# A change to a kernel

A Trainium2 kernel in Tile. Each change is traced through the code before it is run; then its result is given, and at the end why.

## The inputs

From the reference program:

~~~python
D_MODEL = 2048
BATCH = 1
SEQ = 1024
DEPTH = 2
D_MIX = D_MODEL
EPS = 1e-6
SWA_HEAD_DIM = 64
SWA_HEADS = D_MIX // 2 // SWA_HEAD_DIM
SWA_KV_HEADS = 4
SWA_GROUP = SWA_HEADS // SWA_KV_HEADS
SWA_WIDTH = SWA_HEADS * SWA_HEAD_DIM
SWA_KV_WIDTH = SWA_KV_HEADS * SWA_HEAD_DIM
WINDOW = 128
ROT_DIM = SWA_HEAD_DIM // 4
ROPE_THETA = 500000.0
SG_WIDTH = D_MIX // 4
SG_GROUPS = 8
SG_GROUP_DIM = SG_WIDTH // SG_GROUPS
SG_CHUNK = 128
GLA_HEADS = 4
GLA_WIDTH = D_MIX // 4
GLA_DV = GLA_WIDTH // GLA_HEADS
GLA_DK = GLA_DV // 2
GLA_KEY_WIDTH = GLA_HEADS * GLA_DK
GLA_GATE_RANK = 16
GLA_GATE_TAU = 16.0
GLA_CHUNK = 64
IN_SIZES = (SWA_WIDTH, SWA_KV_WIDTH, SWA_KV_WIDTH,
            SG_WIDTH, SG_WIDTH,
            GLA_KEY_WIDTH, GLA_KEY_WIDTH, GLA_WIDTH,
            GLA_GATE_RANK,
            D_MIX)
IN_PROJ_WIDTH = SWA_WIDTH + 2 * SWA_KV_WIDTH + 2 * SG_WIDTH + 2 * GLA_KEY_WIDTH + GLA_WIDTH + GLA_GATE_RANK + D_MIX
_drawn_inputs = setup_inputs
def setup_inputs(seed: int = 0) -> dict:
    key = jax.random.key(seed)
    ks = jax.random.split(key, 17)
    nrm = jax.random.normal
    f32 = jnp.float32
    x = nrm(ks[0], (BATCH, SEQ, D_MODEL), f32)
    c = nrm(ks[1], (BATCH, D_MODEL), f32)
    positions = jax.random.randint(ks[2], (BATCH, 1), 0, 4096, dtype=jnp.int32) + jnp.arange(SEQ, dtype=jnp.int32)[None, :]
    w_mod = nrm(ks[3], (DEPTH, D_MODEL, 3 * D_MODEL), f32) * (0.5 * D_MODEL ** -0.5)
    b_mod = 0.01 * nrm(ks[4], (DEPTH, 3 * D_MODEL), f32)
    g_pre = 1.0 + 0.05 * nrm(ks[5], (DEPTH, D_MODEL), f32)
    g_post = 1.0 + 0.05 * nrm(ks[6], (DEPTH, D_MODEL), f32)
    w_in = nrm(ks[7], (DEPTH, D_MODEL, IN_PROJ_WIDTH), f32) * (D_MODEL ** -0.5)
    w_out = nrm(ks[8], (DEPTH, D_MIX, D_MODEL), f32) * (D_MIX ** -0.5)
    swa_sinks = 0.5 * nrm(ks[9], (DEPTH, SWA_HEADS), f32)
    sg_w = nrm(ks[10], (DEPTH, SG_GROUPS, SG_CHUNK, SG_CHUNK), f32) * (SG_CHUNK ** -0.5)
    sg_b = 1.0 + 0.1 * nrm(ks[11], (DEPTH, SG_GROUPS, SG_CHUNK), f32)
    sg_ln_g = 1.0 + 0.05 * nrm(ks[12], (DEPTH, SG_WIDTH), f32)
    sg_ln_b = 0.02 * nrm(ks[13], (DEPTH, SG_WIDTH), f32)
    gla_w_gate_up = nrm(ks[14], (DEPTH, GLA_GATE_RANK, GLA_KEY_WIDTH), f32) * (GLA_GATE_RANK ** -0.5)
    gla_b_gate = 0.1 * nrm(ks[15], (DEPTH, GLA_KEY_WIDTH), f32)
    gla_norm_g = 1.0 + 0.05 * nrm(ks[16], (DEPTH, GLA_DV), f32)
    return {'x': x, 'c': c, 'positions': positions, 'w_mod': w_mod, 'b_mod': b_mod,
            'g_pre': g_pre, 'g_post': g_post, 'w_in': w_in, 'w_out': w_out, 'swa_sinks': swa_sinks,
            'sg_w': sg_w, 'sg_b': sg_b, 'sg_ln_g': sg_ln_g, 'sg_ln_b': sg_ln_b,
            'gla_w_gate_up': gla_w_gate_up, 'gla_b_gate': gla_b_gate, 'gla_norm_g': gla_norm_g}
def setup_inputs(seed=0):
    import zlib
    import numpy as np
    out = dict(_drawn_inputs(seed))
    spreads = {}
    factors = {'b_mod': 3.028,
     'g_post': 2.672,
     'swa_sinks': 8.0,
     'sg_b': 2.753,
     'sg_ln_g': 7.894,
     'sg_ln_b': 33.546,
     'gla_b_gate': 3.668,
     'gla_norm_g': 3.72}
    for name, (base, spread) in spreads.items():
        noise = np.random.default_rng([zlib.crc32(name.encode()), seed]).standard_normal(out[name].shape)
        drawn = base * np.exp(spread * noise) if base else spread * noise
        out[name] = __import__('jax').numpy.asarray(drawn.astype(out[name].dtype))
    for name, factor in factors.items():
        out[name] = (out[name] * factor).astype(out[name].dtype)
    return out
~~~

## The kernel

This version passes the check below. Parts that the changes do not touch are left out, as marked.

~~~python
from collections import deque
from contextlib import ExitStack
import concourse.bass as bass
import concourse.tile as tile
from concourse import mybir
from concourse.masks import make_identity
from concourse._compat import with_exitstack
F32 = mybir.dt.float32
F32R = mybir.dt.float32r
BF16 = mybir.dt.bfloat16
I32 = mybir.dt.int32
U8 = mybir.dt.uint8
AF = mybir.ActivationFunctionType
ALU = mybir.AluOpType
AX = mybir.AxisListType
PSUM = bass.MemoryType.PSUM
DRAM = bass.MemoryType.DRAM
P = 128
D = 2048
SEQ = 1024
DEPTH = 2
NH = 2
H = SEQ // NH
NT = H // P
NK = D // P
KC = 2
EPS = 1e-6
GROUPS = ("kcq", "q0", "cv", "q1", "zc", "sv", "su", "zb", "za0", "za1")
LAG = {"s": (3, 4), "e": 14, "t": (3, 5)}
GELU_C = 0.7978845608028654
CAP = -640.0
PRIO = 300
WM0 = 9
@with_exitstack
def hybrid_kernel(ctx: ExitStack, tc: tile.TileContext, a, y_out):
    nc = tc.nc
    const = ctx.enter_context(tc.tile_pool(name="const", bufs=1))
    dram = ctx.enter_context(tc.tile_pool(name="dram", bufs=1, space=DRAM))
    act_p = ctx.enter_context(tc.tile_pool(name="act", bufs=16))
    wraw_p = ctx.enter_context(tc.tile_pool(name="wraw", bufs=2))
    whl_p = ctx.enter_context(tc.tile_pool(name="whl", bufs=3))
    t2_p = ctx.enter_context(tc.tile_pool(name="t2", bufs=4))
    sm = ctx.enter_context(tc.tile_pool(name="sm", bufs=2))
    pj = ctx.enter_context(tc.tile_pool(name="pj", bufs=6, space=PSUM))
    mx = ctx.enter_context(tc.tile_pool(name="mx", bufs=2, space=PSUM))
    pools = {}
    V, S, G, PE = nc.vector, nc.scalar, nc.gpsimd, nc.tensor
    def load(out, in_):
        nc.sync.dma_start(out=out, in_=in_)
    def urgent():
        return tc.high_priority(offset=PRIO)
    clock = [0]
    lanes = {}
    def start(name, gen):
        lanes.setdefault(name, [deque(), None, 0])[0].append(gen)
    def step(lane):
        if lane[1] is None:
            if not lane[0]:
                return False
            lane[1] = lane[0].popleft()
        try:
            lane[2] = clock[0] + next(lane[1])
        except StopIteration:
            lane[1] = None
            lane[2] = clock[0]
        return True
    def tick():
        clock[0] += 1
        for lane in lanes.values():
            while (lane[1] is not None or lane[0]) and lane[2] <= clock[0]:
                step(lane)
    def drain(name, until=lambda: False):
        lane = lanes.get(name)
        while lane is not None and not until() and step(lane):
            pass
    def hold(shape=(P, 512), dt=F32):
        return pools["hold"].tile(list(shape), dt, tag="hold", name="hold")
    def t2(shape=(P, 512), dt=F32):
        return t2_p.tile(list(shape), dt, tag="t2", name="t2")
    def junk_tile():
        return sm.tile([P, 512], BF16, tag="junk", name="junk", bufs=1)
    def io_tile():
        return pools["q"].tile([P, 512], F32, tag="q", name="q")
    def mxt():
        return mx.tile([P, 512], F32, tag="mx", name="mx")
    def pjt():
        return pj.tile([P, 512], F32, tag="pj", name="pj")
    def col(n, name):
        return sm.tile([P, n], F32, tag=name, name=name)
    ident = const.tile([P, P], F32, name="ident")
    make_identity(nc, ident)
    ones = const.tile([P, P], F32, name="ones")
    V.memset(ones, 1.0)
    amask = const.tile([P, 2, P], F32, name="amask")
    pmask = const.tile([P, P], U8, name="pmask")
    gmask = const.tile([P, 3, P], U8, name="gmask")
    fcol = const.tile([P, 2], F32, name="fcol")
    load(fcol, a["k_fcol"])
    def rsqrt(out, src, n):
        i = sm.tile([P, n], I32, tag="rq_i", name="rq_i")
        V.tensor_scalar(i, src.bitcast(I32), 1, None, ALU.logical_shift_right)
        V.tensor_scalar(i, i, -1.0, 1597463007.0, ALU.mult, ALU.add)
        yv = i.bitcast(F32)
        for it in range(3):
            w = sm.tile([P, n], F32, tag="rq_w", name="rq_w")
            V.tensor_tensor(w, yv, yv, ALU.mult)
            V.scalar_tensor_tensor(w, w, -0.5, src, ALU.mult, ALU.mult)
            dst = out if it == 2 else sm.tile([P, n], F32, tag="rq_y", name="rq_y")
            V.scalar_tensor_tensor(dst, w, 1.5, yv, ALU.add, ALU.mult)
            yv = dst
    craw = const.tile([P, NK], F32, name="craw")
    load(craw, a["c"])
    sc = const.tile([P, NK], F32, name="sc")
    S.activation(sc, craw, AF.Tanh, scale=0.5)
    V.scalar_tensor_tensor(sc, sc, 1.0, craw, ALU.add, ALU.mult)
    V.tensor_scalar(sc, sc, 0.5, None, ALU.mult)
    cs_d = [[dram.tile([P, H], F32, name=f"cs{h}_{k}") for k in range(2)] for h in range(NH)]
    def rope_tables(h):
        two_pi = 6.283185307179586
        c1 = 6.28125
        c2 = 0.00193500518798828125
        c3 = two_pi - c1 - c2
        magic = 12582912.0
        ang = t2((P, H))
        pi_ = ang.bitcast(I32)
        load(pi_, a["positions"][0:1, h * H:(h + 1) * H].broadcast_to([P, H]))
        V.tensor_copy(ang, pi_)
        V.tensor_scalar(ang, ang, fcol[:, 0:1], None, ALU.mult)
        yield 2
        for k in range(2):
            n = t2((P, H))
            V.tensor_scalar(n, ang, 1.0 / two_pi, 0.25 if k == 0 else 0.0, ALU.mult, ALU.add)
            V.tensor_scalar(n, n, magic, None, ALU.add)
            V.tensor_scalar(n, n, magic, None, ALU.subtract)
            yield 2
            r = t2((P, H))
            V.scalar_tensor_tensor(r, n, -c1, ang, ALU.mult, ALU.add)
            V.scalar_tensor_tensor(r, n, -c2, r, ALU.mult, ALU.add)
            V.scalar_tensor_tensor(r, n, -c3, r, ALU.mult, ALU.add)
            yield 2
            if k == 0:
                V.tensor_scalar(r, r, two_pi / 4, None, ALU.add)
            V.tensor_scalar(r, r, 3.1415925, -3.1415925, ALU.min, ALU.max)
            if k == 1:
                V.tensor_scalar(r, r, fcol[:, 1:2], None, ALU.mult)
            yield 3
            S.activation(r, r, AF.Sin)
            load(cs_d[h][k], r)
            yield 3
    acol = [const.tile([P, NK], F32, name=f"acol{l}") for l in range(DEPTH)]
    bcol = [const.tile([P, NK], F32, name=f"bcol{l}") for l in range(DEPTH)]
    mb = [const.tile([P, 2, NK], F32, name=f"mb{l}") for l in range(DEPTH)]
    gpc = [const.tile([P, NK], F32, name=f"gpc{l}") for l in range(DEPTH)]
    gate_d = [[dram.tile([P, 512], F32, name=f"gate{l}_{n}") for n in range(4)] for l in range(DEPTH)]
    def mod_columns(l, c, acc, partials):
        tp = mxt()
        if partials == P:
            for s in range(4):
                PE.matmul(tp[:, s:s + 1], lhsT=acc[:, s * P:(s + 1) * P], rhs=ones[:, 0:1], start=True, stop=True)
            m = tp[:, 0:4]
        else:
            for s in range(4):
                PE.transpose(tp[:, s * P:(s + 1) * P], acc[:, s * P:(s + 1) * P], ident)
            m = col(4, "mod_m")
            V.tensor_reduce(m, tp.rearrange("p (s r i) -> p s r i", s=4, i=32)[:, :, :, 0], AX.X, ALU.add)
        m = m.rearrange("p (k s) -> p k s", k=2)
        j = slice(2 * c, 2 * c + 2)
        V.tensor_tensor(bcol[l][:, j], m[:, :, 0], mb[l][:, 0, j], ALU.add)
        t = col(2, "mod_t")
        V.tensor_tensor(t, m[:, :, 1], mb[l][:, 1, j], ALU.add)
        V.scalar_tensor_tensor(acol[l][:, j], t, 1.0, gpc[l][:, j], ALU.add, ALU.mult)
    done = set()
    def mod_chunk(l, c):
        acc = pools["ma"].tile([P, 512], F32, tag="ma", name="ma")
        ws = []
        def fetch(k):
            w = pools["wm"].tile([P, 512], F32, tag="wm", name="wm")
            load(w, a["w_mod"][l, c, :, k])
            ws.append(w)
# ... lines 180 to 191 left out
        else:
# ... lines 193 to 200 left out
            V.tensor_tensor(acc, acc, gp, ALU.mult)
            load(gate_d[l][n], acc)
        done.add((l, c))
        yield 2
    rstd = {}
    xsrc = {}
    x1_d = [[dram.tile([4, P, NT, P], F32, name=f"x1_{h}_{n}") for n in range(4)] for h in range(NH)]
    def x_tile(l, h, j):
        return a["x"][h, j] if l == 0 else x1_d[h][j // 4][j % 4]
    def x_row(l, h, n, t):
        src = a["x"][h, 4 * n:4 * n + 4] if l == 0 else x1_d[h][n]
        return src[:, :, t].rearrange("j p c -> p j c")
    def x_stats(h, tile_of):
        ss = sm.tile([P, NT, NK], F32, tag="xss", name="xss", bufs=1)
        for j in range(NK):
            xt = tile_of()
            load(xt, x_tile(0, h, j))
            for t in range(NT):
                junk = junk_tile()
                S.activation(junk[:, 0:P], xt[:, t], AF.Square, accum_out=ss[:, t, j:j + 1])
            yield 4
        finish_stats(0, h, ss)
    def finish_stats(l, h, ss):
        tot = col(NT, "xtot")
        V.tensor_reduce(tot, ss, AX.X, ALU.add)
        V.tensor_scalar(tot, tot, 1.0 / D, EPS, ALU.mult, ALU.add)
        r = const.tile([P, NT], F32, name=f"rstd{l}_{h}")
        rsqrt(r, tot, NT)
        rstd[l, h] = r
    def split(v):
        s = act_p.tile([P, 2, 512], F32R, tag="act", name="act")
        S.copy(s[:, 0], v)
        V.tensor_tensor(s[:, 1], v, s[:, 0].bitcast(F32), ALU.subtract)
        return s
    def h_scale(l, h, xt, eng=V):
        eng.tensor_tensor(xt, xt, rstd[l, h].unsqueeze(2).broadcast_to([P, NT, P]), ALU.mult)
    def h_fill(l, h, j, xt):
        pt = mxt()
        for t in range(NT):
            PE.transpose(pt[:, t * P:(t + 1) * P], xt[:, t], ident)
        v = t2()
        V.tensor_scalar(v, pt, acol[l][:, j:j + 1], bcol[l][:, j:j + 1], ALU.mult, ALU.add)
        return split(v)
    def h_filler_x(h, slots):
        xs = []
        def fetch():
            if len(xs) < NK:
                xt = io_tile()
                load(xt, a["x_f"][len(xs)])
                xs.append(xt)
        for _ in range(3):
            fetch()
        r = hold()
        with urgent():
            diag = t2((P, NT, P))
            for t in range(NT):
                V.tensor_scalar(diag[:, t], ident, rstd[0, h][:, t:t + 1], None, ALU.mult)
            ps = mxt()
            PE.matmul(ps, lhsT=ones, rhs=diag.rearrange("p t c -> p (t c)"), start=True, stop=True)
            S.copy(r, ps)
        def on_k(k):
            with urgent():
                fetch()
                xt = xs[k]
                V.scalar_tensor_tensor(xt, xt, acol[0][:, k:k + 1], r, ALU.mult, ALU.mult)
                b = bcol[0][:, k:k + 1]
                s = act_p.tile([P, 2, 512], F32R, tag="act", name="act")
                S.activation(s[:, 0], xt, AF.Identity, bias=b)
                V.scalar_tensor_tensor(s[:, 1], xt, b, s[:, 0].bitcast(F32), ALU.add, ALU.subtract)
                slots.append(s)
        return on_k
    def h_filler(l, h, slots):
        xs = []
        def fetch():
            if len(xs) < NK:
                xt = io_tile().rearrange("p (t c) -> p t c", t=NT)
                load(xt, x_tile(l, h, len(xs)))
                xs.append(xt)
        for _ in range(3):
            fetch()
        h_scale(l, h, xs[0])
        def on_k(k):
            with urgent():
                fetch()
                if k + 1 < NK:
                    h_scale(l, h, xs[k + 1])
                slots.append(h_fill(l, h, k, xs[k]))
        return on_k
    wsrc = []
# ... lines 290 to 293 left out
    def w_load():
        if wat[0] < len(wsrc):
            src, cols = wsrc[wat[0]]
            wat[0] += 1
            if deep and wat[0] % 2:
                raw = pools["pt"].tile([P, KC, cols], F32, tag="PT", name="wraw2")
            else:
                raw = wraw_p.tile([P, KC, cols], F32, tag="wraw", name="wraw")
            load(raw, src)
            raws.append(raw)
    def w_split():
        if raws:
            raw = raws.popleft()
            hl = whl_p.tile([P, 2] + list(raw.shape[1:]), F32R, tag="whl", name="whl")
            S.copy(hl[:, 0], raw)
            V.tensor_tensor(hl[:, 1], raw, hl[:, 0].bitcast(F32), ALU.subtract)
            ready.append(hl)
            w_load()
    def w_take():
        with urgent():
            w_split()
        return ready.popleft()
    def mm_f(ps, hl, k2, m, slot, k):
        c = slice(m * P, (m + 1) * P)
        whi, wlo = hl[:, 0, k2, c], hl[:, 1, k2, c]
        PE.matmul(ps, lhsT=whi, rhs=slot[:, 0], start=(k == 0), stop=False)
        PE.matmul(ps, lhsT=whi, rhs=slot[:, 1], start=False, stop=False)
        PE.matmul(ps, lhsT=wlo, rhs=slot[:, 0], start=False, stop=(k == NK - 1))
    def mm_t(ps, hl, k2, t, slot, k):
        c = slice(t * P, (t + 1) * P)
        whi, wlo = hl[:, 0, k2], hl[:, 1, k2]
        PE.matmul(ps, lhsT=slot[:, 0, c], rhs=whi, start=(k == 0), stop=False)
        PE.matmul(ps, lhsT=slot[:, 0, c], rhs=wlo, start=False, stop=False)
        PE.matmul(ps, lhsT=slot[:, 1, c], rhs=whi, start=False, stop=(k == NK - 1))
    def group(mm, which, cols, slots, on_k=None):
        ps = [pjt()[:, 0:cols] for _ in which]
        for kc in range(NK // KC):
            hl = w_take()
            for k2 in range(KC):
                k = kc * KC + k2
                for m, w in enumerate(which):
                    mm(ps[m], hl, k2, w, slots[k], k)
                    tick()
                if on_k is not None:
                    on_k(k)
        return ps
    def proj_f(cols, slots, on_k=None):
        return group(mm_f, range(cols // P), 512, slots, on_k)
    def proj_t(cols, slots, on_k=None, toks=range(NT)):
        return group(mm_t, toks, cols, slots, on_k)
    swap = [i + 8 if i < 8 else i - 8 if i < 16 else i for i in range(32)]
    def att():
        return pools["at"].tile([P, 512], F32, tag="at", name="at")
    def rope(dst, raw, cst):
        sh = att()
        V.stream_shuffle(sh, raw, swap)
        V.tensor_tensor(dst, raw, cst[0], ALU.mult)
        V.tensor_tensor(sh, sh, cst[1], ALU.mult)
        V.tensor_tensor(dst, dst, sh, ALU.add)
    def silu2(dst, ps):
        t = t2()
        S.activation(t, ps, AF.Tanh, scale=0.5)
        V.scalar_tensor_tensor(dst, t, 1.0, ps, ALU.add, ALU.mult)
    def gelu2(dst, ps):
        x = t2()
        u = t2()
        with urgent():
            S.copy(x, ps)
        S.activation(u, x, AF.Square)
        V.tensor_scalar(u, u, 0.044715, 1.0, ALU.mult, ALU.add)
        V.tensor_tensor(u, u, x, ALU.mult)
        S.activation(u, u, AF.Tanh, scale=GELU_C)
        V.scalar_tensor_tensor(dst, u, 1.0, x, ALU.add, ALU.mult)
    y_d = [[dram.tile([P, 512], F32, name=f"y{h}_{j}") for j in range(NK)] for h in range(NH)]
    state = {}
    turn = [0]
    states = [const.tile([P, 2, 2, P], F32, name=f"gstate{k}") for k in range(2)]
# ... lines 371 to 374 left out
    wup_t = const.tile([64, 256], F32, name="wup_t")
# ... lines 376 to 388 left out
    def att_split(q):
        qs = pools["qs"].tile([P, 2, H], F32R, tag="qs", name="qs")
        for p in range(2):
            r, o = slice(64 * p, 64 * p + 64), slice(64 - 64 * p, 128 - 64 * p)
            S.copy(qs[r, p], q[r])
            V.tensor_tensor(qs[o, p], q[r], qs[r, p].bitcast(F32), ALU.subtract)
        return qs
    def attention(l, h, g0, qt, vt, cst):
        rope(qt[0], qt[0], cst)
        yield 5
        qs = att_split(qt[0])
        yield 6
        for m in range(4):
            i = 4 * g0 + m
            j = i // 4
            M = pools["m"].tile([P, 2, NT, P], F32, tag="M", name="M")
# ... lines 405 to 452 left out
            for p in range(2):
# ... lines 454 to 456 left out
                pt = pools["pt"].tile([P, 2, NT, P], F32, tag="PT", name="PT")
# ... lines 458 to 474 left out
    def tok_to_y(h, ytok, base):
        for c in range(4):
            tp = mxt()
            for n in range(NT):
                PE.transpose(tp[:, n * P:(n + 1) * P], ytok[n][:, c * P:(c + 1) * P], ident)
            yt = att()
            S.copy(yt, tp)
            load(y_d[h][base + c], yt)
            yield 3
# ... lines 484 to 509 left out
    def gla_scores(l, h, i, cq, ck, b):
# ... lines 511 to 528 left out
        def put(p, ps, m, parts):
            pv = ps.rearrange("p (n t) -> p n t", t=P)
            for e, c in parts:
                V.copy_predicated(sts[p][e, :, c], gmask[e, m, c].unsqueeze(1).broadcast_to(list(sts[p][e, :, c].shape)),
                                  pv[e, :, c])
        rows = [slice(64 * p, 64 * p + 64) for p in range(2)]
        quads = [slice(e, e + 32) for e in range(0, P, 32)]
        def near(lhs, rhs, m):
            ps = [mxt() for _ in range(2)]
            for n in range(NT):
                for e in quads:
                    o = slice(n * P + e.start, n * P + e.stop)
                    for p, r in enumerate(rows):
                        PE.matmul(ps[p][e, o], lhsT=lhs[r, o], rhs=rhs[r, o], start=True, stop=True)
            for p in range(2):
                put(p, ps[p], m, [(e, e) for e in quads])
        xs = []
# ... lines 546 to 550 left out
        ps = [mxt() for _ in range(2)]
        def far(x, hs, n):
            for e in range(0, P, 2 * hs):
                o = n * P + e
                for p, r in enumerate(rows):
                    PE.matmul(ps[p][e:e + hs, o + hs:o + 2 * hs], lhsT=x[r, o:o + hs], rhs=x[r, o + hs:o + 2 * hs],
                              start=True, stop=True)
# ... lines 558 to 578 left out
        S.activation(kk, dq, AF.Exp, scale=-1.0 / 16)
        S.activation(dq, dq, AF.Exp, scale=1.0 / 16)
# ... lines 581 to 586 left out
        S.activation(qd, b, AF.Exp, scale=1.0 / 16)
        el = sm.tile([P, NT], F32, tag=f"el{i}", name=f"el{i}")
# ... lines 589 to 593 left out
        S.activation(kd, kd, AF.Exp, scale=-1.0 / 16)
# ... lines 595 to 602 left out
    def gla_blocks(l, h, res, cv):
        outs = []
        halves = (slice(0, 64), slice(64, P))
        for n in range(NT):
# ... lines 607 to 630 left out
            if not last:
                st = states[turn[0] % 2]
                turn[0] += 1
                for i in range(2):
                    for p, t in enumerate(halves):
                        if first:
                            V.tensor_copy(st[t, p, i], sp[t, i * P:(i + 1) * P])
                        else:
                            V.scalar_tensor_tensor(st[t, p, i], state[l][t, p, i], res[i][2][t, n:n + 1],
                                                   sp[t, i * P:(i + 1) * P], ALU.mult, ALU.add)
                state[l] = st
            yield 7
        ss = sm.tile([P, NT, 4], F32, tag="gss", name="gss")
        for n in range(NT):
            for hd in range(4):
                junk = junk_tile()
                S.activation(junk[:, 0:P], outs[n][:, hd], AF.Square, accum_out=ss[:, n, hd:hd + 1])
        ssf = ss.rearrange("p n h -> p (n h)")
        V.tensor_scalar(ssf, ssf, 1.0 / P, EPS, ALU.mult, ALU.add)
        rs = sm.tile([P, NT, 4], F32, tag="grs", name="grs")
        rsqrt(rs.rearrange("p n h -> p (n h)"), ssf, 16)
        for n in range(NT):
            V.tensor_tensor(outs[n], outs[n], rs[:, n].unsqueeze(2).broadcast_to([P, 4, P]), ALU.mult)
            yield 1
        return outs
    def in_phase(l, h, slots, pre=None):
        cst = []
        for k in range(2):
            t = pools["cs"].tile([P, H], F32, tag=f"cs{k}", name=f"cs{k}")
            load(t, cs_d[h][k])
            cst.append(t)
        def evac(n, tile_of, ps, scale=1.0):
            out = []
            with tc.high_priority(offset=600):
                for m in range(n):
                    t = tile_of()
                    if scale == 1.0:
                        S.copy(t, ps[m])
                    else:
                        S.activation(t, ps[m], AF.Copy, scale=scale)
                    out.append(t)
            return out
        def keys(kraw):
            for j in range(2):
                rope(kraw[j], kraw[j], cst)
                yield 5
                split_keys(j, kraw[j], h == 0)
                yield 5
        ps = pre or proj_f(512, slots)
        kraw = evac(2, t2, ps)
        cq = evac(2, hold, ps[2:], 0.125)
        start("att", keys(kraw))
        ps = ps[4:] + proj_f(P, slots) if pre else proj_f(256, slots)
        ck = evac(2, hold, ps)
        ps = proj_t(272, slots)
        vt = evac(4, lambda: pools["v"].tile([P, 272], F32, tag="v", name="v"), ps)
        vt = [vprev.get(l)] + vt
        vprev[l] = vt[-1]
        res = []
        outs = []
        def gla_a():
            b = yield from gates(l, [t[:, 256:272] for t in vt[1:]])
            for i in range(2):
                res.append((yield from gla_scores(l, h, i, cq[i], ck[i], b[i])))
        def gla_b(cv):
            outs.extend((yield from gla_blocks(l, h, res, cv)))
        start("gla", gla_a())
        qt = evac(4, io_tile, proj_f(512, slots))
        start("att", attention(l, h, 0, qt, vt, cst))
        cv = evac(4, hold, proj_t(512, slots))
        start("gla", gla_b(cv))
        ps = proj_f(512, slots)
        drain("att", until=lambda: lanes["att"][1] is None)
        qt = evac(4, io_tile, ps)
        start("att", attention(l, h, 1, qt, vt, cst))
        ps = proj_t(512, slots)
        zt = []
        for n in range(NT):
            t = hold()
            with urgent():
                silu2(t, ps[n])
            zt.append(t)
        def gla_c():
            gn = t2()
            load(gn.rearrange("p (h d) -> p h d", h=4), a["gla_norm_g"][l:l + 1].unsqueeze(1).broadcast_to([P, 4, P]))
            for n in range(NT):
                V.scalar_tensor_tensor(zt[n], zt[n], 0.5, gn, ALU.mult, ALU.mult)
                of = outs[n].rearrange("p h d -> p (h d)")
                V.tensor_tensor(of, of, zt[n], ALU.mult)
                yield 2
            yield from tok_to_y(h, [o.rearrange("p h d -> p (h d)") for o in outs], 12)
        start("gla", gla_c())
        ps = proj_t(512, slots)
        vn = []
        for n in range(NT):
            vn.append(hold())
            gelu2(vn[n], ps[n])
        def norm():
            mv = sm.tile([P, NT, 2], F32, tag="ln_mv", name="ln_mv")
            for n in range(NT):
                st = col(6, "ln_st")
                V.bn_stats(st, vn[n])
                V.bn_aggr(mv[:, n], st)
# ... lines 734 to 748 left out
        ps = proj_f(512, slots)
# ... lines 750 to 754 left out
        ps = proj_f(512, slots)
# ... lines 756 to 786 left out
        def za(ps, g):
            out = []
            with urgent():
                for m in range(4):
                    s = hold()
                    silu2(s, ps[m])
                    yt = io_tile()
                    load(yt, y_d[h][4 * g + m])
                    V.tensor_tensor(s, s, yt, ALU.mult)
                    out.append(s)
            return out
        ps = proj_f(512, slots)
# ... lines 799 to 803 left out
        def fetch():
            if len(yts) < 8:
                yt = io_tile()
                load(yt, y_d[h][8 + len(yts)])
                yts.append(yt)
        def on_k(k):
            with urgent():
                if k >= 1:
                    fetch()
                if k < 4:
                    ys.append(split(s0[k]))
                elif k < 12:
                    ys.append(split(yts[k - 4]))
        ps = proj_f(512, slots, on_k)
# ... lines 818 to 821 left out
    def out_phase(l, h, ys, fill, cuts=(tuple(range(NT)),)):
        og = {}
        xr = {}
        ss = sm.tile([P, NT, 4], F32, tag="oss", name="oss")
        def finals(toks):
# ... lines 827 to 830 left out
            ro = col(nt, "ro")
            rsqrt(ro, tot, nt)
            sx = sm.tile([P, NT, 4], F32, tag="xss4", name="xss4")
            todo = [(t, n) for n in range(4) for t in toks]
            def fetch(t, n):
                if (t, n) not in xr:
                    xr[t, n] = t2()
                    load(xr[t, n].rearrange("p (j c) -> p j c", j=4), x_row(l, h, n, t))
            for i, (t, n) in enumerate(todo):
                for nxt in todo[i:i + 2]:
                    fetch(*nxt)
                o = og[t, n]
                m = toks.index(t)
                V.scalar_tensor_tensor(o, o, ro[:, m:m + 1], xr[t, n], ALU.mult, ALU.add)
                if l == DEPTH - 1:
                    r0 = h * H + t * P
                    load(y_out[0, r0:r0 + P, n * 512:(n + 1) * 512], o)
                else:
                    S.activation(junk_tile(), o, AF.Square, accum_out=sx[:, t, n:n + 1])
                    load(x_row(l + 1, h, n, t), o.rearrange("p (j c) -> p j c", j=4))
                yield 3
            if l < DEPTH - 1:
                finish_stats(l + 1, h, sx)
        for n in range(4):
            gt = pools["gp"].tile([P, 512], F32, tag="gp", name="gp")
            drain("mod", until=lambda: (l, 8 + n) in done)
            load(gt, gate_d[l][n])
            for toks in cuts if n == 3 else (tuple(range(NT)),):
                if n == 3 and len(cuts) > 1 and toks == cuts[-1]:
                    spare = [io_tile() for _ in range(4)] + [k[:, 0:512].bitcast(F32) for k in kh]
                    for n2 in range(4):
                        for t in toks:
                            xr[t, n2] = spare.pop(0)
                            load(xr[t, n2].rearrange("p (j c) -> p j c", j=4), x_row(l, h, n2, t))
                ps = proj_t(512, ys, fill() if n == 3 and fill else None, toks)
                with urgent():
                    for m, t in enumerate(toks):
                        S.activation(junk_tile(), ps[m], AF.Square, accum_out=ss[:, t, n:n + 1])
                        o = hold()
                        V.tensor_tensor(o, ps[m], gt, ALU.mult)
                        og[t, n] = o
                if n == 3:
                    start("fin", finals(toks))
    phases = [(l, h) for l in range(DEPTH) for h in range(NH)]
    for l, h in phases:
        G_ = [(a["w_in"][l, k], 512) for k in range(len(GROUPS))]
        seq = [G_[0], (a["w_ck"][l], 256), (a["w_vcg"][l], 272)] + G_[1:]
        if (l, h) == (0, 0):
            seq = [(a["w_ck"][l, :, :, P:], P)] + seq[2:]
        cuts = [[(src[:, k:k + KC], c) for k in range(0, NK, KC)] for src, c in seq]
        outs_ = [[(a["w_out"][l, n][:, k:k + KC], 512) for k in range(0, NK, KC)] for n in range(4)]
        cuts += outs_ + (outs_[3:] if (l, h) == phases[-1] else [])
        for c in cuts:
            wsrc.extend(c)
    slots = []
    with tc.tile_pool(name="start", bufs=1) as st:
        scb = st.tile([P, NK, 32], F32, name="scb")
        V.tensor_copy(scb, sc.unsqueeze(2).broadcast_to([P, NK, 32]))
        xg = [st.tile([P, 4, NT, P], F32, name=f"x0_{g}") for g in range(4)]
        ss0 = sm.tile([P, NT, 4], F32, tag="xss4", name="xss4")
        load(mb[0], a["b_mod_col"][0])
        load(gpc[0], a["g_pre"][0])
        ws = deque()
        raw_a, raw_b, hl_a, hl_b = deque(), deque(), deque(), deque()
        def first_load(c):
            if c < 8:
                k = slice(c * KC, (c + 1) * KC)
                pool, tag = (st, "raw_a") if c % 3 == 2 else (wraw_p, "wraw")
                r = pool.tile([P, KC, 512], F32, tag=tag, name="raw_a")
                load(r, a["w_in"][0, 0, :, k])
                raw_a.append(r)
                r = st.tile([P, KC, P], F32, name="raw_b", bufs=3)
                load(r, a["w_ck"][0, :, k, 0:P])
                raw_b.append(r)
        def first_split(c):
            if c < 8:
                for raw, hls, cols in ((raw_a, hl_a, 512), (raw_b, hl_b, P)):
                    r = raw.popleft()
                    if cols == P:
                        hl = st.tile([P, 2, KC, P], F32R, name="hl_b", bufs=2)
                    else:
                        hl = whl_p.tile([P, 2, KC, 512], F32R, tag="whl", name="whl")
                    S.copy(hl[:, 0], r)
                    V.tensor_tensor(hl[:, 1], r, hl[:, 0].bitcast(F32), ALU.subtract)
                    hls.append(hl)
        def mod_load(i):
            if i < 64:
                w = st.tile([P, 2, 512], F32, name="wm0", bufs=WM0)
                load(w, a["w_mod"][0, i // 8, :, 2 * (i % 8):2 * (i % 8) + 2])
                ws.append(w)
        for i in range(WM0 - 1):
            mod_load(i)
        for g in range(4):
            load(xg[g], a["x"][0, 4 * g:4 * g + 4].rearrange("j p t c -> p j t c"))
        for _ in rope_tables(0):
            pass
        first_load(0)
        for g in range(4):
            for t in range(NT):
                S.activation(junk_tile().rearrange("p (j c) -> p j c", j=4), xg[g][:, :, t], AF.Square,
                             accum_out=ss0[:, t, g:g + 1])
        finish_stats(0, 0, ss0)
        psk = [pjt() for _ in range(5)]
        mps = pjt()
        def work():
            for c in range(8):
                if c < 7:
                    first_split(c + 1)
                    first_load(c + 3)
                else:
                    w_split()
                    w_split()
                if c in (5, 6):
                    w_load()
                hls = [hl_a.popleft(), hl_b.popleft()]
                for k2 in range(KC):
                    k = c * KC + k2
                    for m in range(5):
                        mm_f(psk[m], hls[m // 4], k2, m % 4, slots[k], k)
                        yield
        def tail(c, acc):
            mod_columns(0, c, acc, 4)
            yield
            for j in (2 * c, 2 * c + 1):
                pt = mxt()
                for t in range(NT):
                    PE.transpose(pt[:, t * P:(t + 1) * P], xg[j // 4][:, j % 4, t], ident)
                v = t2()
                V.tensor_scalar(v, pt, acol[0][:, j:j + 1], bcol[0][:, j:j + 1], ALU.mult, ALU.add)
                slots.append(split(v))
                yield
        todo = work()
        rest = iter(())
        at = [0]
        def go(n=1):
            for _ in range(n):
                if at[0] // 5 < min(len(slots), NK):
                    at[0] += 1
                    next(todo)
        first_split(0)
        for c in range(8):
            for q in range(8):
                mod_load(8 * c + q + WM0 - 1)
                w = ws.popleft()
                for kk in range(2):
                    k = 2 * q + kk
                    r = 32 * (k % 4)
                    PE.matmul(mps[r:r + 32, :], lhsT=scb[:, k], rhs=w[:, kk], start=(k < 4), stop=(k >= 12))
                if q in (2, 3):
                    h_scale(0, 0, xg[c // 2][:, 2 * (c % 2) + q - 2], G)
                if c == 0 and q in (2, 5):
                    first_load(1 + q // 4)
                if q >= 1:
                    next(rest, None)
                go()
            acc = st.tile([P, 512], F32, name="mod_acc", bufs=2)
            with urgent():
                S.copy(acc, mps)
            go(2)
            rest = tail(c, acc)
            if c in (0, 7):
                for _ in rest:
                    pass
        for _ in todo:
            pass
    load(mb[1], a["b_mod_col"][1])
    load(gpc[1], a["g_pre"][1])
    load(amask, a["k_amask"])
    pm32 = t2((P, P), I32)
    load(pm32, a["k_pmask"])
    V.tensor_copy(pmask, pm32)
    gm32 = t2((P, 3, P), I32)
    load(gm32, a["k_gmask"])
    V.tensor_copy(gmask, gm32)
    for l in range(DEPTH):
        s_ = const.tile([P, 16], F32, name=f"nsink{l}")
        load(s_, a["swa_sinks"][l:l + 1].broadcast_to([P, 16]))
        V.tensor_scalar(s_, s_, -1.0, None, ALU.mult)
        nsink.append(s_)
        b_ = const.tile([P, 2], F32, name=f"bgate{l}")
# ... lines 1011 to 1015 left out
    for name, bufs in (("hold", 16), ("gp", 1), ("cs", 1), ("v", 6), ("q", 4), ("qs", 1), ("m", 1), ("pt", 2), ("wm", 2), ("at", 2),
                       ("ma", 1), ("kk", 1)):
        pools[name] = ctx.enter_context(tc.tile_pool(name=name, bufs=bufs))
    kh = [pools["kk"].tile([P, P + H], F32R, name=f"kh{g}") for g in range(4)]
    kl = [pools["kk"].tile([P, P + H], F32R, name=f"kl{j}") for j in range(2)]
    start("mod", iter((60,)))
    for n in range(4):
        start("mod", mod_chunk(0, 8 + n))
    start("mod", rope_tables(1))
    start("mod", x_stats(1, lambda: pools["wm"].tile([P, NT, P], F32, tag="wm", name="wm")))
    for c in range(12):
        start("mod", mod_chunk(1, c))
    pre = psk
    for k, (l, h) in enumerate(phases):
        ys = in_phase(l, h, slots, pre)
        pre = None
        slots = []
        def fill(k=k, slots=slots):
            l2, h2 = phases[k + 1]
            if l2 != l:
                drain("mod")
            drain("mod", until=lambda: (l2, h2) in rstd)
            drain("fin")
            return h_filler(l2, h2, slots) if l2 else h_filler_x(h2, slots)
        if k + 1 < len(phases):
            out_phase(l, h, ys, fill)
        else:
            deep.append(True)
            w_load()
            w_load()
            out_phase(l, h, ys, None, ((0, 1), (2, 3)))
    drain("fin")
_INS = ["x", "x_f", "c", "positions", "w_mod", "b_mod", "b_mod_col", "g_pre", "g_post", "w_in", "w_vcg", "w_ck",
        "w_out", "swa_sinks", "sg_w", "sg_b", "sg_ln_g", "sg_ln_b", "gla_w_gate_up", "gla_b_gate", "gla_norm_g",
        "k_amask", "k_pmask", "k_gmask", "k_fcol"]
def layout(i):
    import numpy as np
    L = DEPTH
# ... lines 1054 to 1058 left out
    w = i["w_in"]
    def ktiles(cols):
        m = w[:, :, cols]
        return m.reshape(L, 16, P, -1).transpose(0, 2, 1, 3)
    r = np.arange
    cols = {
        "kcq": np.concatenate([r(1024, 1280), r(2560, 2816)]),
        "q0": qc[:512], "q1": qc[512:],
        "sv": r(2048, 2560), "su": r(1536, 2048), "zb": r(4624, 5136),
        "cv": r(3072, 3584), "zc": r(5136, 5648),
        "za0": 3600 + qc[:512], "za1": 3600 + qc[512:],
    }
    o = {}
    o["w_in"] = np.stack([ktiles(cols[g]) for g in GROUPS], axis=1)
    o["w_vcg"] = ktiles(np.concatenate([r(1280, 1536), r(3584, 3600)]))
    o["w_ck"] = ktiles(r(2816, 3072))
    rows = np.concatenate([qc[:512], r(1024, 2048), qc[512:]])
    o["w_out"] = i["w_out"][:, rows].reshape(L, 16, P, 4, 512).transpose(0, 3, 2, 1, 4)
    o["x"] = i["x"].reshape(NH, NT, P, 16, P).transpose(0, 3, 2, 1, 4)
    o["x_f"] = i["x"][0, H:].T.reshape(16, P, H)
    o["c"] = i["c"].reshape(16, P).T
    o["positions"] = i["positions"]
    wm = i["w_mod"].reshape(L, 16, P, 3 * D)
    shift, scale, gate = (wm[..., k * D:(k + 1) * D] for k in range(3))
    ss = np.stack([shift.reshape(L, 16, P, 8, 2, P), scale.reshape(L, 16, P, 8, 2, P)], axis=5)
    chunks = np.concatenate([ss.reshape(L, 16, P, 8, 512), gate.reshape(L, 16, P, 4, 512)], axis=3)
    o["w_mod"] = chunks.transpose(0, 3, 2, 1, 4)
    o["b_mod"] = i["b_mod"]
    o["b_mod_col"] = i["b_mod"].reshape(L, 3, 16, P)[:, 0:2].transpose(0, 3, 1, 2)
    o["g_pre"] = i["g_pre"].reshape(L, 16, P).transpose(0, 2, 1)
    o["g_post"] = i["g_post"]
    o["swa_sinks"] = i["swa_sinks"][:, heads]
    o["sg_w"] = i["sg_w"].transpose(0, 3, 1, 2)
    o["sg_b"] = i["sg_b"].reshape(L, 4, 2, P).transpose(0, 2, 1, 3)
    o["sg_ln_g"] = i["sg_ln_g"]
    o["sg_ln_b"] = i["sg_ln_b"]
    o["gla_w_gate_up"] = i["gla_w_gate_up"]
    o["gla_b_gate"] = i["gla_b_gate"].reshape(L, 2, P).transpose(0, 2, 1)
    o["gla_norm_g"] = i["gla_norm_g"]
    k, q = np.meshgrid(r(P), r(P), indexing="ij")
    o["k_amask"] = np.stack([k <= q, k > q], axis=1).astype(np.float32)
    o["k_pmask"] = (q <= k).astype(np.int32)
    def lev(hs):
        return (k // (2 * hs) == q // (2 * hs)) & (k % (2 * hs) < hs) & (q % (2 * hs) >= hs)
# ... lines 1103 to 1109 left out
def kernel(**inputs):
# ... lines 1111 to 1118 left out
    for name in _INS:
        a = _np.ascontiguousarray(laid[name])
        arrays[f"in_{name}_dram"] = a
        args[name] = nc.dram_tensor(f"in_{name}_dram", a.shape, _mybir.dt.from_np(a.dtype), kind="ExternalInput").ap()
    out = nc.dram_tensor("out_0_dram", (1, SEQ, D), _mybir.dt.float32, kind="ExternalOutput").ap()
# ... lines 1124 to 1128 left out
~~~

## The check

Each version is built for the chip and then run in the instruction-level simulator with its race detector on. The run must end, and the outputs must be finite and agree with the reference within bounds. A version can fail by a data race, a semaphore race, a deadlock, NaN or inf, wrong values, a read of memory that it has not written, or a refusal by the build. The simulator fills memory that was never written with NaN and refuses most reads of bytes that still belong to an earlier tile. Tile gives a tile its slot at its first write; tiles of one tag take their slots in the order in which the code first writes them, while other ready work may be reordered; a deadlock over slots is found when the kernel is built. The race detector takes semaphore waits and drains, with what follows from them, as order. Queue order serves between TensorE's matmuls and transposes, except in the row-tile case below; on another engine it does not order a compute instruction's write after an earlier compute instruction's read, whatever the distance. It also counts as data races, when nothing orders them, two engines on one PSUM bank and 32-partition quadrant, reads included; two matmuls from different row tiles of one tiling mode into one bank and quadrant; and two Pool instructions in which different Q7 cores both read or both write the same 16 partitions, the cores being counted from each operand's start partition. A wait on an engine's compute instruction covers its earlier compute instructions. Most reads of SBUF or PSUM bytes last written under another tensor's name are refused, padding included.

## Change 1, to the kernel above

~~~diff
--- before.py
+++ after.py
@@ -30,7 +30,7 @@
 GELU_C = 0.7978845608028654
 CAP = -640.0
 PRIO = 300
-WM0 = 9
+WM0 = 12
 @with_exitstack
 def hybrid_kernel(ctx: ExitStack, tc: tile.TileContext, a, y_out):
     nc = tc.nc
@@ -96,16 +96,16 @@
     gmask = const.tile([P, 3, P], U8, name="gmask")
     fcol = const.tile([P, 2], F32, name="fcol")
     load(fcol, a["k_fcol"])
-    def rsqrt(out, src, n):
-        i = sm.tile([P, n], I32, tag="rq_i", name="rq_i")
+    def rsqrt(out, src, n, pool=sm):
+        i = pool.tile([P, n], I32, tag="rq_i", name="rq_i")
         V.tensor_scalar(i, src.bitcast(I32), 1, None, ALU.logical_shift_right)
         V.tensor_scalar(i, i, -1.0, 1597463007.0, ALU.mult, ALU.add)
         yv = i.bitcast(F32)
         for it in range(3):
-            w = sm.tile([P, n], F32, tag="rq_w", name="rq_w")
+            w = pool.tile([P, n], F32, tag="rq_w", name="rq_w")
             V.tensor_tensor(w, yv, yv, ALU.mult)
             V.scalar_tensor_tensor(w, w, -0.5, src, ALU.mult, ALU.mult)
-            dst = out if it == 2 else sm.tile([P, n], F32, tag="rq_y", name="rq_y")
+            dst = out if it == 2 else pool.tile([P, n], F32, tag="rq_y", name="rq_y")
             V.scalar_tensor_tensor(dst, w, 1.5, yv, ALU.add, ALU.mult)
             yv = dst
     craw = const.tile([P, NK], F32, name="craw")
@@ -246,7 +246,7 @@
         def fetch():
             if len(xs) < NK:
                 xt = io_tile()
-                load(xt, a["x_f"][len(xs)])
+                load(xt, a["x_f"][1, len(xs)])
                 xs.append(xt)
         for _ in range(3):
             fetch()
@@ -680,8 +680,7 @@
         kraw = evac(2, t2, ps)
         cq = evac(2, hold, ps[2:], 0.125)
         start("att", keys(kraw))
-        ps = ps[4:] + proj_f(P, slots) if pre else proj_f(256, slots)
-        ck = evac(2, hold, ps)
+        ck = evac(2, hold, ps[4:] if pre else proj_f(256, slots))
         ps = proj_t(272, slots)
         vt = evac(4, lambda: pools["v"].tile([P, 272], F32, tag="v", name="v"), ps)
         vt = [vprev.get(l)] + vt
@@ -876,7 +875,7 @@
         G_ = [(a["w_in"][l, k], 512) for k in range(len(GROUPS))]
         seq = [G_[0], (a["w_ck"][l], 256), (a["w_vcg"][l], 272)] + G_[1:]
         if (l, h) == (0, 0):
-            seq = [(a["w_ck"][l, :, :, P:], P)] + seq[2:]
+            seq = seq[2:]
         cuts = [[(src[:, k:k + KC], c) for k in range(0, NK, KC)] for src, c in seq]
         outs_ = [[(a["w_out"][l, n][:, k:k + KC], 512) for k in range(0, NK, KC)] for n in range(4)]
         cuts += outs_ + (outs_[3:] if (l, h) == phases[-1] else [])
@@ -884,113 +883,115 @@
             wsrc.extend(c)
     slots = []
     with tc.tile_pool(name="start", bufs=1) as st:
+        load(mb[0], a["b_mod_col"][0])
+        load(gpc[0], a["g_pre"][0])
+        xq = [act_p.tile([P, 2, H], F32, tag="act", name="xq") for _ in range(8)]
+        for c in range(8):
+            load(xq[c], a["x_f"][0, 2 * c:2 * c + 2].rearrange("j p t -> p j t"))
         scb = st.tile([P, NK, 32], F32, name="scb")
         V.tensor_copy(scb, sc.unsqueeze(2).broadcast_to([P, NK, 32]))
-        xg = [st.tile([P, 4, NT, P], F32, name=f"x0_{g}") for g in range(4)]
-        ss0 = sm.tile([P, NT, 4], F32, tag="xss4", name="xss4")
-        load(mb[0], a["b_mod_col"][0])
-        load(gpc[0], a["g_pre"][0])
         ws = deque()
         raw_a, raw_b, hl_a, hl_b = deque(), deque(), deque(), deque()
         def first_load(c):
             if c < 8:
                 k = slice(c * KC, (c + 1) * KC)
-                pool, tag = (st, "raw_a") if c % 3 == 2 else (wraw_p, "wraw")
-                r = pool.tile([P, KC, 512], F32, tag=tag, name="raw_a")
+                r = wraw_p.tile([P, KC, 512], F32, tag="wraw", name="raw_a")
                 load(r, a["w_in"][0, 0, :, k])
                 raw_a.append(r)
-                r = st.tile([P, KC, P], F32, name="raw_b", bufs=3)
-                load(r, a["w_ck"][0, :, k, 0:P])
+                r = st.tile([P, KC, 256], F32, name="raw_b", bufs=2)
+                load(r, a["w_ck"][0, :, k])
                 raw_b.append(r)
         def first_split(c):
             if c < 8:
-                for raw, hls, cols in ((raw_a, hl_a, 512), (raw_b, hl_b, P)):
+                for raw, hls, cols in ((raw_a, hl_a, 512), (raw_b, hl_b, 256)):
                     r = raw.popleft()
-                    if cols == P:
-                        hl = st.tile([P, 2, KC, P], F32R, name="hl_b", bufs=2)
+                    if cols == 256:
+                        hl = st.tile([P, 2, KC, cols], F32R, name="hl_b", bufs=2)
                     else:
-                        hl = whl_p.tile([P, 2, KC, 512], F32R, tag="whl", name="whl")
+                        hl = whl_p.tile([P, 2, KC, cols], F32R, tag="whl", name="whl")
                     S.copy(hl[:, 0], r)
                     V.tensor_tensor(hl[:, 1], r, hl[:, 0].bitcast(F32), ALU.subtract)
                     hls.append(hl)
-        def mod_load(i):
-            if i < 64:
-                w = st.tile([P, 2, 512], F32, name="wm0", bufs=WM0)
-                load(w, a["w_mod"][0, i // 8, :, 2 * (i % 8):2 * (i % 8) + 2])
-                ws.append(w)
-        for i in range(WM0 - 1):
-            mod_load(i)
-        for g in range(4):
-            load(xg[g], a["x"][0, 4 * g:4 * g + 4].rearrange("j p t c -> p j t c"))
-        for _ in rope_tables(0):
-            pass
+        def mod_load(c, qs=range(8)):
+            if c < 8:
+                for q in qs:
+                    w = st.tile([P, 2, 512], F32, name="wm0", bufs=WM0)
+                    load(w, a["w_mod"][0, c, :, 2 * q:2 * q + 2])
+                    ws.append(w)
+        mod_load(0)
         first_load(0)
-        for g in range(4):
-            for t in range(NT):
-                S.activation(junk_tile().rearrange("p (j c) -> p j c", j=4), xg[g][:, :, t], AF.Square,
-                             accum_out=ss0[:, t, g:g + 1])
-        finish_stats(0, 0, ss0)
-        psk = [pjt() for _ in range(5)]
-        mps = pjt()
+        mod_load(1, range(4))
+        sums = mxt()
+        for c in range(8):
+            sq = st.tile([P, 2, H], F32, name="sq", bufs=2)
+            S.activation(sq, xq[c], AF.Square)
+            s2 = st.tile([P, H], F32, name="s2", bufs=2)
+            V.tensor_tensor(s2, sq[:, 0], sq[:, 1], ALU.add)
+            PE.matmul(sums, lhsT=ones, rhs=s2, start=(c == 0), stop=(c == 7))
+        r0 = st.tile([P, H], F32, name="r0")
+        V.tensor_scalar(r0, sums, 1.0 / D, EPS, ALU.mult, ALU.add)
+        rsqrt(r0, r0, H, st)
+        psk = [pjt() for _ in range(6)]
         def work():
             for c in range(8):
                 if c < 7:
                     first_split(c + 1)
-                    first_load(c + 3)
+                    first_load(c + 2)
                 else:
                     w_split()
                     w_split()
-                if c in (5, 6):
+                if c in (6, 7):
                     w_load()
                 hls = [hl_a.popleft(), hl_b.popleft()]
                 for k2 in range(KC):
                     k = c * KC + k2
-                    for m in range(5):
+                    for m in range(6):
                         mm_f(psk[m], hls[m // 4], k2, m % 4, slots[k], k)
                         yield
-        def tail(c, acc):
-            mod_columns(0, c, acc, 4)
-            yield
-            for j in (2 * c, 2 * c + 1):
-                pt = mxt()
-                for t in range(NT):
-                    PE.transpose(pt[:, t * P:(t + 1) * P], xg[j // 4][:, j % 4, t], ident)
-                v = t2()
-                V.tensor_scalar(v, pt, acol[0][:, j:j + 1], bcol[0][:, j:j + 1], ALU.mult, ALU.add)
-                slots.append(split(v))
-                yield
-        todo = work()
-        rest = iter(())
-        at = [0]
-        def go(n=1):
-            for _ in range(n):
-                if at[0] // 5 < min(len(slots), NK):
-                    at[0] += 1
-                    next(todo)
-        first_split(0)
-        for c in range(8):
-            for q in range(8):
-                mod_load(8 * c + q + WM0 - 1)
+        def mod_products(mps, part):
+            for q in range(4 * part, 4 * part + 4):
                 w = ws.popleft()
                 for kk in range(2):
                     k = 2 * q + kk
                     r = 32 * (k % 4)
                     PE.matmul(mps[r:r + 32, :], lhsT=scb[:, k], rhs=w[:, kk], start=(k < 4), stop=(k >= 12))
-                if q in (2, 3):
-                    h_scale(0, 0, xg[c // 2][:, 2 * (c % 2) + q - 2], G)
-                if c == 0 and q in (2, 5):
-                    first_load(1 + q // 4)
-                if q >= 1:
-                    next(rest, None)
-                go()
+        def columns(c, mps):
             acc = st.tile([P, 512], F32, name="mod_acc", bufs=2)
+            S.copy(acc, mps)
+            mod_columns(0, c, acc, 4)
+        def fill(c):
+            for j in range(2):
+                k = 2 * c + j
+                xt, b = xq[c][:, j], bcol[0][:, k:k + 1]
+                V.scalar_tensor_tensor(xt, xt, acol[0][:, k:k + 1], r0, ALU.mult, ALU.mult)
+                s = act_p.tile([P, 2, 512], F32R, tag="act", name="act")
+                S.activation(s[:, 0], xt, AF.Identity, bias=b)
+                V.scalar_tensor_tensor(s[:, 1], xt, b, s[:, 0].bitcast(F32), ALU.add, ALU.subtract)
+                slots.append(s)
+        todo = work()
+        def go(n):
+            for _ in range(n):
+                next(todo)
+        first_split(0)
+        for c in range(8):
+            mps = mxt()
+            mod_products(mps, 0)
+            if c:
+                go(5)
+            mod_load(c + 1, range(4, 8))
+            if c == 0:
+                first_load(1)
+            mod_products(mps, 1)
+            mod_load(c + 2, range(4))
             with urgent():
-                S.copy(acc, mps)
-            go(2)
-            rest = tail(c, acc)
-            if c in (0, 7):
-                for _ in rest:
+                columns(c, mps)
+                fill(c)
+            if c:
+                go(7)
+            if c == 1:
+                for _ in rope_tables(0):
                     pass
+        go(12)
         for _ in todo:
             pass
     load(mb[1], a["b_mod_col"][1])
@@ -1075,7 +1076,7 @@
     rows = np.concatenate([qc[:512], r(1024, 2048), qc[512:]])
     o["w_out"] = i["w_out"][:, rows].reshape(L, 16, P, 4, 512).transpose(0, 3, 2, 1, 4)
     o["x"] = i["x"].reshape(NH, NT, P, 16, P).transpose(0, 3, 2, 1, 4)
-    o["x_f"] = i["x"][0, H:].T.reshape(16, P, H)
+    o["x_f"] = i["x"][0].T.reshape(16, P, NH, H).transpose(2, 0, 1, 3)
     o["c"] = i["c"].reshape(16, P).T
     o["positions"] = i["positions"]
     wm = i["w_mod"].reshape(L, 16, P, 3 * D)
~~~

### Trace

1. Hunks in order.
   - `WM0` goes from 9 to 12 (tag `wm0`).
   - `rsqrt` takes `pool=sm`; tags `rq_i`, `rq_w`, `rq_y` follow that pool.
   - `h_filler_x` reads `a["x_f"][1, k]`.
   - `in_phase` takes `ck` from `ps[4:]` when `pre` is given; the weight list for (0,0) drops its `w_ck` entry.
   - The start block loads x feature-major into eight `xq` tiles (pool `act_p`, tag `act`). It forms sums of squares on TensorE in an `mx` bank and runs `rsqrt(r0, r0, H, st)`. It uses six `psk` banks, takes `mps` from `mx`, and fills slots from `xq`.
   - `layout` gives `x_f` the shape [2, 16, 128, 512].

2. `x_f`: `i["x"][0].T` is [2048, 1024]. `reshape(16, P, NH, H)` then `transpose(2, 0, 1, 3)` gives [h, j, p, t]. `[1, k]` is then the old second half, and `[0, 2c:2c+2]` rearranged to `p j t` is [128, 2, 512], the shape of `xq[c]`. Indexing is right.

3. SBUF. The start pool before: 2048 (scb) + 32768 (xg) + 4096 (raw_a) + 3072 (raw_b) + 4096 (hl_b) + 36864 (wm0) + 4096 (mod_acc) = 87040 bytes per partition. After: 2048 (scb) + 4096 (raw_b) + 8192 (hl_b) + 49152 (wm0) + 8192 (sq) + 4096 (s2) + 2048 (r0) + 6144 (three rq tags) + 4096 (mod_acc) = 88064. The pools opened once `start` has closed hold about 95600 (`hold` 32768, `kk` 15360, `q` 8192, `pt` 8192 and the rest), beside the same outer pools. That later peak is unchanged and larger, so space closes.

4. PSUM. `pj` has 6 bufs and `psk` takes all 6. `mx` has 2: `sums` is released after `V.tensor_scalar(r0, sums, ...)`, then the `tp` of `mod_columns` and the next trip's `mps` can be live together, which makes two. `S.copy(acc, mps)` releases `mps` before the next trip's product needs a slot. The `mps` products go to four column quadrants with K=128, a single row tile, so no row-tile conflict arises. No bank is short.

5. Does the `wm0` order hold? `mod_load(0)` queues 8 and `mod_load(1, range(4))` 4 more, 12 in all. Trip c=0 pops 4, loads (1, 4..7), pops 4, loads (2, 0..3). A middle trip, c=3, pops its own 0..3, loads (4, 4..7), pops 4..7, loads (5, 0..3). Trip c=7 loads nothing. Every write into a reused slot follows products already issued in code order.

6. `work` yields 16*6 = 96 times. `go(5)` and `go(7)` on trips 1..7 make 84, and `go(12)` makes 96. On trip 1 the twelve steps cover k=0,1, with slots 0,1 present; on trip 7 they cover k=12,13. No index is missing. `wraw` keeps two raws: `w_load` at c=6 and the two `w_split` calls at c=7 each find a raw.

7. `rsqrt` in its new pool. The line `rsqrt(r0, r0, H, st)` puts the scratch in `st`, opened as `tc.tile_pool(name="start", bufs=1)`. None of the three `pool.tile` calls gives `bufs`, so each tag has one slot. In `sm` each had two.
   - `rq_i`: one tile, 2048 bytes, no reuse.
   - it=0: `rq_w` tile 1 is written, and `rq_y` tile 1 is first written by `V.scalar_tensor_tensor(dst, w, 1.5, yv, ...)`, with `yv` the bitcast of `rq_i`. Then `yv = dst`.
   - it=1: `rq_w` tile 2 is first written by `V.tensor_tensor(w, yv, yv, ALU.mult)`. Tile 1 of that tag had its last read in it=0, so the slot frees.
   - it=1, last line: `dst` is `rq_y` tile 2, and this is its first write. The same instruction reads `yv`, which is `rq_y` tile 1.

8. Can tile 1 of `rq_y` give up its slot before that instruction? Its release depends on every accessor, and this instruction is one. The instruction needs the slot in order to write tile 2. With one slot for the tag it waits on a release that waits on the instruction itself. No other ready work breaks this: `dst = out if it == 2` spares only the third trip. The cycle is in the schedule on every order, so the scheduler finds it while building.

9. Aliasing of `out` and `src` as `r0`: `src` is last read in the `-0.5` line of it=2 and `out` is written by the next line, so values would be right. The bitcast of `src` to I32 has equal width. Neither matters ahead of step 8.

10. The `act` tag, on its own. `act_p` has 16 slots. The eight `xq` tiles take 8, and `fill(c)` first-writes two slot tiles per trip. Slot tiles stay live, because `in_phase` reads `slots` in every later projection.
    - c=0: 8 held, then 10; `xq[0]` is released after its second `V.scalar_tensor_tensor(s[:, 1], xt, b, ...)`, leaving 9.
    - c=3: 11 held, 13 at the peak, 12 after.
    - c=6: 14 held, 16 at the peak, 15 after.
    - c=7: 15 held (14 slot tiles and `xq[7]`). k=14 makes 16. For k=15, `S.activation(s[:, 0], xt, AF.Identity, bias=b)` is the first write of a 17th tile and reads `xt = xq[7][:, 1]`.
    `xq[7]` is released only after that activation and the subtract behind it. The slot tiles are released only after projections that need slot 15. This is a second cycle of the same kind, on every schedule.

11. Operands of the new instructions: `V.scalar_tensor_tensor` with `acol` and `r0` reads SBUF from partition 0. `PE.matmul(sums, lhsT=ones, rhs=s2)` is F32 with 512 columns, one bank. `S.activation(sq, xq[c], AF.Square)` reads loaded bytes. `acol` and `bcol` columns 2c, 2c+1 are written by `mod_columns(0, c, ...)` before `fill(c)`. `cs_d[0]` is written by `rope_tables(0)` at c=1, ahead of `in_phase`. No unwritten read shows.

12. `ck` from `ps[4:]`: `psk[4:6]` hold columns 0..255 of `w_ck`, through `hls[m // 4]` with m=4,5 and `m % 4` = 0,1. The dropped entry in `seq` matches. The hidden parts of `layout` and `in_phase` are not needed.

13. Weighing: values, shapes, space and banks hold. Two slot cycles stand, neither dependent on timing. First met is the second `rq_y` tile in a one-slot tag, written by the instruction that reads the first; behind it is the 17th `act` tile. The forecast is a deadlock over slots, reported while the kernel is built.

Verdict before the run: it deadlocks (chance of passing: 2 in 100).

### Result

The version deadlocked.

~~~text
DeadlockException: Deadlock detected!
Tile rq_y_269 (needed by I-270, InstTensorScalarPtr from kernel.py::109) is waiting for a slot of tag 'rq_y' (without tag= or offset=, a tile's tag is its name) of pool 'start' (bufs=1); all of that tag's slots are held by rq_y_264.
Tile hl_b_485 (needed by I-486, InstTensorCopy from kernel.py::912) is waiting for a slot of tag 'hl_b' (without tag= or offset=, a tile's tag is its name) of pool 'start' (bufs=2); all of that tag's slots are held by hl_b_284, hl_b_357.
Tile whl_582 (needed by I-583, InstTensorCopy from kernel.py::912) is waiting for a slot of tag 'whl' (without tag= or offset=, a tile's tag is its name) of pool 'whl' (bufs=3); all of that tag's slots are held by whl_281, whl_354, whl_482.
Tile raw_b_590 (needed by I-591, InstDMACopy from kernel.py::49) is waiting for a slot of tag 'raw_b' (without tag= or offset=, a tile's tag is its name) of pool 'start' (bufs=2); all of that tag's slots are held by raw_b_362, raw_b_490.
Tile raw_a_688 (needed by I-689, InstDMACopy from kernel.py::49) is waiting for a slot of tag 'wraw' of pool 'wraw' (bufs=2); all of that tag's slots are held by raw_a_488, raw_a_588.
If the tiles on a line above must be live at the same time, raise bufs= for their tag or give some of them another tag.
  line 1125, in kernel: with _tile.TileContext(nc) as tc:
~~~

## Trying a fix

Steps 7 and 8 found this: rq_y_269, needed by I-270, waits for the single slot of 'rq_y' in pool 'start', held by rq_y_264. One repair is two slots there. Step 10's seventeenth 'act' tile needs mending too: one xq tile can leave act_p.

~~~diff
--- before.py
+++ after.py
@@ -106,5 +106,5 @@
             V.tensor_tensor(w, yv, yv, ALU.mult)
             V.scalar_tensor_tensor(w, w, -0.5, src, ALU.mult, ALU.mult)
-            dst = out if it == 2 else pool.tile([P, n], F32, tag="rq_y", name="rq_y")
+            dst = out if it == 2 else pool.tile([P, n], F32, tag="rq_y", name="rq_y", bufs=2)
             V.scalar_tensor_tensor(dst, w, 1.5, yv, ALU.add, ALU.mult)
             yv = dst
@@ -886,5 +886,6 @@
         load(mb[0], a["b_mod_col"][0])
         load(gpc[0], a["g_pre"][0])
-        xq = [act_p.tile([P, 2, H], F32, tag="act", name="xq") for _ in range(8)]
+        xq = [act_p.tile([P, 2, H], F32, tag="act", name="xq") for _ in range(7)]
+        xq.append(st.tile([P, 2, H], F32, name="xq7"))
         for c in range(8):
             load(xq[c], a["x_f"][0, 2 * c:2 * c + 2].rearrange("j p t -> p j t"))
~~~

Two rq_y slots let the second tile be written while the first is read. With seven xq tiles in act_p, trip 6 peaks at 15 and trip 7 at exactly 16 slot tiles. The start pool grows by 2048 and 4096 bytes to 94208, just below the later pools' printed 95616. The remaining risk is a space miscount or a race hidden by the deadlock; both look small. Chance of passing: 85 in 100.

The patched version passed the check.

The run confirms that the patched version builds and passes in the simulator; it was not run on a chip. The message of the failed run bears out the `rq_y` hunk. No run shows that the `act` hunk is needed: that cycle rests on step 10's count. The patch cures both slot waits and keeps the whole change, at the price of 6144 more bytes per partition in `start`. Scratch in `sm`, whose `bufs=2` gives `rq_y` two slots, would also avoid the first wait. It would take three tags of two 2048-byte slots in a pool that stays open beside the later pools, and no run shows that this fits.

## Why change 1 failed

The rule, which the message and the check's account of slots bear out: a tile waits for a slot of its tag until an earlier holder is released, and a holder is released only after all its accessors. Before the change, `rsqrt` drew its scratch from `sm`, whose `bufs=2` gave the second tile its own slot. On `act` the same rule holds across tiles that stay live for later projections; before the change x lay in `xg`, outside that tag.

On a chip. The build stops while the instructions are being ordered, so no program exists and nothing reaches a chip.

The trace in hindsight. The forecast was right, and steps 7 and 8 decided it. Step 10's second cycle stands on recount but was not run alone. The patched version does not have it: `xq[7]` lies in `st`, and by trip 7 the other seven `xq` tiles are released, so the 16 slot tiles fill `act_p` exactly. The space totals of step 3 (87040 and 88064) and the 96 steps of step 6 recount correctly.

To carry over. When a helper's scratch moves to another pool, or its input buffers share a tag with its outputs, count the slots at each instruction that first writes a new tile of that tag. When every slot is held by the tile it reads or by tiles that can only be released after it, that instruction waits on itself.
